# A change to a kernel

A Trainium2 kernel in raw Bass. Each change is traced through the code before it is run; then its result is given, and at the end why.

## The inputs

From the reference program:

~~~python
D_MODEL = 1024
BATCH = 1
SEQ = 512
DEPTH = 1
HEAD_DIM = 64
FOX_HEADS = 4
DIFF_HEADS = 4
DIL_HEADS = 8
FOX_W = FOX_HEADS * HEAD_DIM
DIFF_W = DIFF_HEADS * HEAD_DIM
DIL_W = DIL_HEADS * HEAD_DIM
MIX_W = FOX_W + DIFF_W + DIL_W
DIFF_QK_DIM = HEAD_DIM // 2
IN_COLS = 3 * MIX_W + FOX_HEADS
Q_BLOCK = 128
DIL_CONFIGS = ((128, 1), (512, 4), (2048, 16))
MEM_TOKENS = 256
MEM_HEADS = 4
MEM_HEAD_DIM = D_MODEL // MEM_HEADS
D_FF = 2816
CONV_WIDTH = 3
ALPHA = (2 * DEPTH) ** 0.25
BETA = (8 * DEPTH) ** -0.25
LN_EPS = 1e-5
NEG_INF = -1e30
FORGET_BIAS_INIT = 3.0
kernel_name = 'hybrid_fox_diff_dilated_postnorm_decoder'
_drawn_inputs = setup_inputs
def setup_inputs(seed: int = 0) -> dict:
    key = jax.random.key(seed)
    ks = jax.random.split(key, 24)
    f32 = jnp.float32
    nrm = lambda k, shape, scale: jax.random.normal(k, shape, f32) * scale
    gain = lambda k, shape: 1.0 + 0.02 * jax.random.normal(k, shape, f32)
    return {
        'x': jax.random.normal(ks[0], (BATCH, SEQ, D_MODEL), f32),
        'mem': jax.random.normal(ks[1], (BATCH, MEM_TOKENS, D_MODEL), f32),
        'w_in': nrm(ks[2], (DEPTH, D_MODEL, IN_COLS), D_MODEL ** -0.5),
        'b_f': FORGET_BIAS_INIT + nrm(ks[3], (DEPTH, FOX_HEADS), 0.1),
        'lambda_q1': nrm(ks[4], (DEPTH, DIFF_QK_DIM), 0.1),
        'lambda_k1': nrm(ks[5], (DEPTH, DIFF_QK_DIM), 0.1),
        'lambda_q2': nrm(ks[6], (DEPTH, DIFF_QK_DIM), 0.1),
        'lambda_k2': nrm(ks[7], (DEPTH, DIFF_QK_DIM), 0.1),
        'diff_norm_g': gain(ks[8], (DEPTH, HEAD_DIM)),
        'w_o': nrm(ks[9], (DEPTH, MIX_W, D_MODEL), MIX_W ** -0.5 * BETA),
        'ln1_g': gain(ks[10], (DEPTH, D_MODEL)),
        'ln1_b': nrm(ks[11], (DEPTH, D_MODEL), 0.02),
        'w_mq': nrm(ks[12], (DEPTH, D_MODEL, D_MODEL), D_MODEL ** -0.5),
        'w_mkv': nrm(ks[13], (DEPTH, D_MODEL, 2 * D_MODEL), D_MODEL ** -0.5),
        'w_mo': nrm(ks[14], (DEPTH, D_MODEL, D_MODEL), D_MODEL ** -0.5 * BETA),
        'ln2_g': gain(ks[15], (DEPTH, D_MODEL)),
        'ln2_b': nrm(ks[16], (DEPTH, D_MODEL), 0.02),
        'w_up': nrm(ks[17], (DEPTH, D_MODEL, 2 * D_FF), D_MODEL ** -0.5),
        'conv_w': nrm(ks[18], (DEPTH, CONV_WIDTH, 1, 2 * D_FF), CONV_WIDTH ** -0.5),
        'conv_b': nrm(ks[19], (DEPTH, 2 * D_FF), 0.02),
        'w_down': nrm(ks[20], (DEPTH, D_FF, D_MODEL), D_FF ** -0.5 * BETA),
        'ln3_g': gain(ks[21], (DEPTH, D_MODEL)),
        'ln3_b': nrm(ks[22], (DEPTH, D_MODEL), 0.02),
    }
def setup_inputs(seed=0):
    import zlib
    import numpy as np
    out = dict(_drawn_inputs(seed))
    spreads = {}
    factors = {'b_f': 64.0,
     'lambda_q1': 5.396,
     'lambda_k1': 6.806,
     'lambda_q2': 8.0,
     'lambda_k2': 8.0,
     'diff_norm_g': 23.374,
     'ln1_g': 2.785,
     'ln1_b': 2.704,
     'ln2_g': 2.726,
     'ln2_b': 2.734,
     'conv_b': 6.616,
     'ln3_g': 7.534,
     'ln3_b': 7.754}
    for name, (base, spread) in spreads.items():
        noise = np.random.default_rng([zlib.crc32(name.encode()), seed]).standard_normal(out[name].shape)
        drawn = base * np.exp(spread * noise) if base else spread * noise
        out[name] = __import__('jax').numpy.asarray(drawn.astype(out[name].dtype))
    for name, factor in factors.items():
        out[name] = (out[name] * factor).astype(out[name].dtype)
    return out
~~~

## The kernel

This version passes the check below. Parts that the changes do not touch are left out, as marked.

~~~python
from contextlib import ExitStack
import numpy as np
import concourse.bass as bass
from concourse import mybir
F32 = mybir.dt.float32
F32R = mybir.dt.float32r
I32 = mybir.dt.int32
ALU = mybir.AluOpType
ACT = mybir.ActivationFunctionType
AX = mybir.AxisListType
P = 128
SEQ = 512
D = 1024
MEM = 256
HD = 64
FOX, DIFF, DIL = 4, 4, 8
FOX_W, DIFF_W, DIL_W = FOX * HD, DIFF * HD, DIL * HD
HEADS = FOX + DIFF + DIL
D_FF = 2816
MEM_HEADS = 4
TT = SEQ // P
KT = D // P
MT = MEM // P
FT = D_FF // P
UNIT = 2048
HALF = 512
ALPHA = 2.0 ** 0.25
LN_EPS = 1e-5
NEG = -1e30
BIG = 3e38
LAM_INIT = 0.2
N_SLOPES = DIFF + DIL
SLOPES = [float(np.float32(2.0 ** (-8.0 * j / N_SLOPES))) for j in range(1, N_SLOPES + 1)]
DIFF_SLOPES = SLOPES[::N_SLOPES // DIFF]
DIL_SLOPES = [s for j, s in enumerate(SLOPES) if j % (N_SLOPES // DIFF)]
PHASES = [("qk", "fm", 8, 2), ("v", "tm", 4, 4), ("mv", "tm", 4, 2), ("wo", "tm", 4, 4),
# ... lines 37 to 43 left out
N_UNITS = _u
DOWN_KT = [2, 4, 4, 4, 4, 4]
DOWN_K0 = [0, 2, 6, 10, 14, 18]
def chunks_through(phase, n):
    return CHUNK0[phase] + CHUNKS[phase] * n
HEAD_ORDER = [FOX + h for h in range(DIFF)] + list(range(FOX)) + list(range(FOX + DIFF, HEADS))
STEPS = [(hp, i) for hp in range(HEADS) for i in range(TT)]
N_STEPS = len(STEPS)
def is_diff(hp):
    return hp < DIFF
def is_fox(hp):
    return DIFF <= hp < DIFF + FOX
def maps_of(s):
    return [2 * s, 2 * s + 1] if is_diff(STEPS[s][0]) else [DIFF * TT + s]
N_MAPS = maps_of(N_STEPS - 1)[-1] + 1
def bias_item(s):
    hp, i = STEPS[s]
    if is_diff(hp):
        return hp
    if is_fox(hp):
        return DIFF + (hp - DIFF) * TT + i
    return DIFF + FOX * TT + hp - DIFF - FOX
N_ITEMS = bias_item(N_STEPS - 1) + 1
LAST_MAP_OF_ITEM = [max(maps_of(s)[-1] for s in range(N_STEPS) if bias_item(s) == n) for n in range(N_ITEMS)]
HEAD_BLOCKS = TT * (TT + 1) // 2
def prob_place(m):
    s = next(t for t in range(N_STEPS) if m in maps_of(t))
    hp, i = STEPS[s]
    slot = maps_of(s).index(m) if is_diff(hp) else (hp - DIFF) % 2
    before = s - TT if is_diff(hp) or hp == DIFF else s - 2 * TT
    return (slot * HEAD_BLOCKS + i * (i + 1) // 2) * P, before
FILL = 3
FILL_STARTS = [2, 11, 40, 49]
FILL_STEPS = 3 * KT // FILL
AHEAD = 2
PAIR_LAG = 10
TURN_OF_STEP, TURN_OF_PAIR = {}, {}
# ... lines 81 to 84 left out
STEP_OF_TURN = {t: s for s, t in TURN_OF_STEP.items()}
PAIR_OF_TURN = {t: p for p, t in TURN_OF_PAIR.items()}
S_BANKS = [4, 5, 0]
FILL_BANK = 1
T_BANKS = [6, 7]
O_BANKS = [2, 3]
def qk_place(hp, j):
    head = HEAD_ORDER[hp]
    if is_diff(hp):
        h = head - FOX
        return 4 + h // 2, 6 + h // 2, (h % 2) * HD + j * HD // 2, HD // 2
    if is_fox(hp):
        return head // 2, 2 + head // 2, (head % 2) * HD, HD
    g = head - FOX - DIFF
    tile = 8 + 4 * (g // 4) + (g % 4) // 2
    return tile, tile + 2, (g % 2) * HD, HD
def build_layer(nc, x, mem, w_in, b_f, lq1, lk1, lq2, lk2, diff_g, w_o, ln1_g, ln1_b, w_mq, w_mkv,
# ... lines 102 to 105 left out
    def sb(name, shape, dt=F32, stack=ctx):
        return stack.enter_context(nc.sbuf_tensor(name, shape, dt))
    def sem(name):
        return ctx.enter_context(nc.semaphore(name))
    with ctx:
        x_tok = sb("x_tok", [P, TT, D])
        act_hi = sb("act_hi", [P, KT, SEQ], F32R)
        act_lo = sb("act_lo", [P, KT, SEQ], F32R)
# ... lines 114 to 128 left out
        mem_v = sb("mem_v", [P, MT, D], F32, memory_memory)
# ... lines 130 to 152 left out
        xq_t = sb("xq_t", [P, KT, SEQ], F32, cross)
        xp = sb("xp", [P, 4, MEM], F32, cross)
        xp_t = sb("xp_t", [P, 2, MT, SEQ], F32, cross)
        x_neg_max = sb("x_neg_max", [P, MEM_HEADS * TT], F32, cross)
# ... lines 157 to 162 left out
        ps = ctx.enter_context(nc.psum_tensor("ps", [P, 8, HALF], F32))
# ... lines 164 to 167 left out
        def rms_t(p):
            return qk_t[:, 4 + p, :]
# ... lines 170 to 226 left out
        o_lo_done = sem("o_lo_done")
        res_done = [sem(f"res_done{n}") for n in range(3)]
# ... lines 229 to 239 left out
        x_exp_done = sem("x_exp_done")
# ... lines 241 to 244 left out
        xo_hi_done = sem("xo_hi_done")
        xo_lo_done = sem("xo_lo_done")
        tap2_done = sem("tap2_done")
        tap1_done = sem("tap1_done")
        conv_done = sem("conv_done")
# ... lines 250 to 252 left out
        gate_lo_done = sem("gate_lo_done")
# ... lines 254 to 261 left out
        def fm_src(w, c0, n):
            return w[0].rearrange("(k p) c -> p k c", p=P)[:, :, bass.ds(c0, n)]
        def tm_src(w, k0, nk, c0, n):
            return w[0].rearrange("(k p) c -> p k c", p=P)[:, k0:k0 + nk, bass.ds(c0, n)]
        def fm_slot(t, s):
            return t[:, s, :].rearrange("p (k c) -> p k c", k=KT)
        def tm_slot(t, s, nk=4):
            return t[:, s, 0:nk * HALF].rearrange("p (k c) -> p k c", k=nk)
        doubled = [UNIT0["v"], UNIT0["v"] + 1]
        def loaded_value(u):
            return 16 * (u // 2 + 1 + sum(1 for d in doubled if d % 2 == u % 2 and d <= u))
        FQ, FK, FV, FF = 0, FOX_W, 2 * FOX_W, 3 * FOX_W
        DQ = FF + FOX
        DK, DV = DQ + DIFF_W, DQ + 2 * DIFF_W
        CQ = DQ + 3 * DIFF_W
        CK, CV = CQ + DIL_W, CQ + 2 * DIL_W
        block = ctx.enter_context(nc.Block())
        @block.sync
        def _(sp):
            def load(u, dst, src, last_wait=None):
                if u >= 2:
                    sp.wait_ge(split_done, u - 1)
                sp.dma_start(dst, src).then_inc(raw_loaded[u % 2], 16)
            def load_tm_halves(phase, w, c0):
                for h in range(2):
                    for k in range(2):
                        load(UNIT0[phase] + 2 * h + k, tm_slot(raw, k), tm_src(w, 4 * k, 4, c0 + HALF * h, HALF))
            sp.dma_start(x_tok[:, 0, :], x[0, 0:P, :]).then_inc(x_loaded[0], 16)
            for t in range(1, TT):
                sp.dma_start(x_tok[:, t, :], x[0, t * P:(t + 1) * P, :]).then_inc(x_loaded[t], 16)
            for n, c in enumerate([FQ, FK, DQ, DK, CQ, CK, CQ + 256, CK + 256]):
                load(n, fm_slot(raw, n % 2), fm_src(w_in, c, 256))
            for k in range(2):
                load(UNIT0["v"] + k, tm_slot(raw, k)[:, :, 0:FOX_W], tm_src(w_in, 4 * k, 4, FV, FOX_W))
                sp.dma_start(tm_slot(raw, k)[:, :, FOX_W:HALF],
                             tm_src(w_in, 4 * k, 4, DV, DIFF_W)).then_inc(raw_loaded[k], 16)
            for k in range(2):
                load(UNIT0["v"] + 2 + k, tm_slot(raw, k), tm_src(w_in, 4 * k, 4, CV, HALF))
            load_tm_halves("mv", w_mkv, D)
            load_tm_halves("wo", w_o, 0)
            sp.wait_ge(scored, N_MAPS)
            sp.dma_start(side_gain[:, 0, :], ln1_g.to_broadcast([P, D])).then_inc(gains_loaded[0], 16)
            sp.dma_start(side_gain[:, 1, :], ln1_b.to_broadcast([P, D])).then_inc(gains_loaded[0], 16)
            load_tm_halves("mk", w_mkv, 0)
            for n in range(4):
                load(UNIT0["mq"] + n, fm_slot(raw, n % 2), fm_src(w_mq, 256 * n, 256))
            sp.wait_ge(ln_applied[0], TT)
            sp.dma_start(side_gain[:, 0, :], ln2_g.to_broadcast([P, D])).then_inc(gains_loaded[1], 16)
            sp.dma_start(side_gain[:, 1, :], ln2_b.to_broadcast([P, D])).then_inc(gains_loaded[1], 16)
            load_tm_halves("mo", w_mo, 0)
            u0 = UNIT0["up"]
            with sp.Fori(0, FT // 2) as t:
                for s in range(2):
                    sp.wait_ge(split_done, 2 * t + (u0 + s - 1))
                    sp.dma_start(fm_slot(raw, s), fm_src(w_up, 256 * t + s * D_FF, 256)).then_inc(raw_loaded[s], 16)
            u0 = UNIT0["down"]
            with sp.Fori(0, 2) as h:
                for n in range(6):
                    sp.wait_ge(split_done, 6 * h + (u0 + n - 1))
                    sp.dma_start(tm_slot(raw, n % 2, DOWN_KT[n]),
                                 tm_src(w_down, DOWN_K0[n], DOWN_KT[n], HALF * h, HALF)).then_inc(raw_loaded[n % 2], 16)
            sp.wait_ge(gate_lo_done, 2 + FT)
            sp.dma_start(side_gain[:, 0, :], ln3_g.to_broadcast([P, D])).then_inc(gains_loaded[2], 16)
            sp.dma_start(side_gain[:, 1, :], ln3_b.to_broadcast([P, D])).then_inc(gains_loaded[2], 16)
            for t in range(TT):
                sp.wait_ge(ln_applied[2], t + 1)
                sp.dma_start(out[0, t * P:(t + 1) * P, :], x_tok[:, t, :]).then_inc(stored, 16)
            sp.wait_ge(stored, 16 * TT)
        @block.gpsimd
        def _(pool):
# ... lines 332 to 345 left out
            def split(u, s, free_chunks, n=UNIT):
                pool.wait_ge(raw_loaded[s], loaded_value(u))
                if free_chunks is not None:
                    pool.wait_ge(dense_done, free_chunks)
                pool.tensor_scalar(w_hi[:, s, 0:n], raw[:, s, 0:n], 1.0, 0.0, ALU.mult, ALU.add).then_inc(hi_split, 1)
                pool.wait_ge(hi_split, u + 1)
                pool.tensor_tensor(w_lo[:, s, 0:n], raw[:, s, 0:n], w_hi[:, s, 0:n].bitcast(F32),
                                   ALU.subtract).then_inc(split_done, 1)
# ... lines 354 to 357 left out
            def split_units(first, last):
                for u in range(first, last):
                    split(u, u % 2, chunks_to[u - 1] if u >= 2 else None)
# ... lines 361 to 409 left out
            with pool.Fori(0, 2) as h:
                for n in range(6):
# ... lines 412 to 416 left out
                    pool.tensor_scalar(w_hi[:, s, 0:w], raw[:, s, 0:w], 1.0, 0.0, ALU.mult,
                                       ALU.add).then_inc(hi_split, 1)
                    pool.wait_ge(hi_split, rounded)
                    pool.tensor_tensor(w_lo[:, s, 0:w], raw[:, s, 0:w], w_hi[:, s, 0:w].bitcast(F32),
                                       ALU.subtract).then_inc(split_done, 1)
        @block.tensor
        def _(pe):
            PASSES = [(w_hi, act_hi), (w_hi, act_lo), (w_lo, act_hi)]
            def fm_unit(s, done_value, bank, bank_free, act_parts=(act_hi, act_lo), width=SEQ):
                a_hi, a_lo = act_parts
                pe.wait_ge(split_done, done_value)
                for q in range(2):
                    bank_free(q)
                    for k in range(KT):
                        for n, (w, a) in enumerate([(w_hi, a_hi), (w_hi, a_lo), (w_lo, a_hi)]):
                            mm = pe.matmul(ps[:, bank + q, 0:width], fm_slot(w, s)[:, k, q * P:(q + 1) * P],
                                           a[:, k, 0:width], start=(k == 0 and n == 0),
                                           stop=(k == KT - 1 and n == 2))
                    mm.then_inc(dense_done, 1)
            def tm_unit(s, done_value, a_hi, a_lo, k0, nk, first, last, bank_free, tiles):
                pe.wait_ge(split_done, done_value)
                for t in range(tiles):
                    if first:
                        bank_free(t)
                    for k in range(nk):
                        for n, (w, a) in enumerate([(w_hi, a_hi), (w_hi, a_lo), (w_lo, a_hi)]):
                            mm = pe.matmul(ps[:, t, :], a[:, k0 + k, t * P:(t + 1) * P], tm_slot(w, s, nk)[:, k, :],
                                           start=(first and k == 0 and n == 0),
                                           stop=(last and k == nk - 1 and n == 2))
                    mm.then_inc(dense_done, 1)
            def tm_phase(phase, evac, a_hi=act_hi, a_lo=act_lo, tiles=TT):
                pe.sem_inc(evac, tiles)
                with pe.Fori(0, 2) as h:
                    for k in range(2):
                        tm_unit(k, 2 * h + (UNIT0[phase] + k + 1), a_hi, a_lo, 4 * k, 4, k == 0, k == 1,
                                lambda t: pe.wait_ge(evac, tiles * h + (t + 1)), tiles)
            def fm_phase(phase, evac, pairs):
                pe.sem_inc(evac, 4)
                with pe.Fori(0, pairs) as t:
                    for s in range(2):
                        fm_unit(s, 2 * t + (UNIT0[phase] + s + 1), 2 * s,
                                lambda q, s=s: pe.wait_ge(evac, 4 * t + (2 * s + q + 1)))
            pe.wait_ge(ident_made, 1)
            for n in range(2 * TT):
# ... lines 461 to 465 left out
                for k in range(4):
                    mm = pe.transpose(ps[:, 4 + n % 4, k * P:(k + 1) * P],
                                      x_tok[:, t, (4 * g + k) * P:(4 * g + k + 1) * P], ident[:, :])
                mm.then_inc(x_turned, 1)
            pe.wait_ge(x_lo_done, 2 * TT)
            pe.wait_ge(gate_chain, 2)
            for k in range(KT):
                for n, (w, a) in enumerate([(wff_hi, act_hi), (wff_hi, act_lo), (wff_lo, act_hi)]):
                    mm = pe.matmul(ps[0:FOX, 4, :], w[:, k, :], a[:, k, :], start=(k == 0 and n == 0),
                                   stop=(k == KT - 1 and n == 2))
            mm.then_inc(ff_summed, 1)
            fm_phase("qk", qk_evac, 4)
            pe.wait_ge(gate_chain, 6)
# ... lines 479 to 505 left out
            def scores(s):
                hp, i = STEPS[s]
                for j, m in enumerate(maps_of(s)):
                    if m < 2:
                        pe.wait_ge(forget_k_ready, FOX)
                    if m >= len(S_BANKS):
                        pe.wait_ge(scored, m - len(S_BANKS) + 1)
                    tq, tk, r, d = qk_place(hp, j)
                    pe.matmul(ps[:, S_BANKS[m % len(S_BANKS)], 0:(i + 1) * P], qk_t[r:r + d, tq, i * P:(i + 1) * P],
                              qk_t[r:r + d, tk, 0:(i + 1) * P], start=True, stop=True).then_inc(qk_done, 1)
            def turn_bank_free(turn):
                last = turn - 2
                if last in STEP_OF_TURN:
                    pe.wait_ge(prob_t_ready, STEP_OF_TURN[last] + 1)
                elif last in PAIR_OF_TURN:
                    pe.wait_ge(rms_scaled, 2 * PAIR_OF_TURN[last] + 1)
            def turn_probs(s):
                hp, i = STEPS[s]
                turn = TURN_OF_STEP[s]
                turn_bank_free(turn)
                pe.wait_ge(normed, s + 1)
                c, _ = prob_place(maps_of(s)[0])
                for b in range(i + 1):
                    mm = pe.transpose(ps[:, T_BANKS[turn % 2], b * P:(b + 1) * P],
                                      prob[:, c + b * P:c + (b + 1) * P], ident[:, :])
                mm.then_inc(turned, 1)
            def weigh_values(s):
                hp, i = STEPS[s]
                head = HEAD_ORDER[hp]
                pe.wait_ge(prob_t_ready, s + 1)
                if i == 0 and hp % 2 == 0 and hp >= 4:
                    pe.wait_ge(o_lo_done, hp // 2 - 1)
                r = (hp % 2) * HD
                for b in range(i + 1):
                    mm = pe.matmul(ps[r:r + HD, O_BANKS[hp // 2 % 2], i * P:(i + 1) * P],
                                   v_tok[:, b, head * HD:(head + 1) * HD], prob_t[:, s % 2, b * P:(b + 1) * P],
                                   start=(b == 0), stop=(b == i))
                mm.then_inc(pv_done, 1)
            def sum_squares(p):
                turn = TURN_OF_PAIR[p]
                turn_bank_free(turn)
                pe.wait_ge(ones_made, 3)
                pe.wait_ge(squared, p + 1)
                pe.matmul(ps[:, T_BANKS[turn % 2], :], head_ones[:, :], rms_t(p), start=True,
                          stop=True).then_inc(rms_summed, 1)
            def fill(k):
                for n, first in enumerate(FILL_STARTS):
# ... lines 553 to 563 left out
                    if k == first + FILL_STEPS - 1:
                        mm.then_inc(mv_half, 1) if t == 0 else mm.then_inc(dense_done, 2 * CHUNKS["mv"])
            for s in range(AHEAD + 1):
                scores(s)
# ... lines 568 to 577 left out
            def turn_z(n):
                pe.wait_ge(z_ready[n], TT)
                for k in range(KT):
                    if k >= 4:
                        pe.wait_ge([y_by_act, y_by_vec][k % 2][n], k // 2 - 1)
                    for t in range(TT):
                        mm = pe.transpose(ps[:, 4 + k % 4, t * P:(t + 1) * P], x_tok[:, t, k * P:(k + 1) * P],
                                          ident[:, :])
                    mm.then_inc(z_turned[n], 1)
            pe.wait_ge(o_lo_done, HEADS // 2)
            tm_phase("wo", res_done[0])
            pe.wait_ge(res_done[0], 4 + 8)
            tm_phase("mk", mk_evac, mem_hi, mem_lo, MT)
            turn_z(0)
            pe.wait_ge(mk_evac, MT + 4)
            for n in range(4):
                pe.wait_ge([y_by_act, y_by_vec][n % 2][0], n // 2 + 3)
                for f in range(2):
                    for m in range(MT):
                        c = (2 * n + f) * P
                        mm = pe.transpose(ps[:, 4 + n, (2 * f + m) * P:(2 * f + m + 1) * P],
                                          mem_k[:, m, c:c + P], ident[:, :])
                mm.then_inc(mk_turned, 1)
            pe.wait_ge(z_lo_done[0], KT)
            fm_phase("mq", mq_evac, 2)
            def x_scores(c):
                h, i = c // TT, c % TT
                if c == 0:
                    pe.wait_ge(mq_evac, 4 + KT)
                    pe.wait_ge(mk_ready, 4)
                if c >= 2:
                    pe.wait_ge(x_exp_done, c - 1)
                for f in range(2):
                    mm = pe.matmul(ps[:, 4 + c % 2, 0:MEM], xq_t[:, 2 * h + f, i * P:(i + 1) * P],
                                   mem_kt[:, 2 * h + f, :], start=(f == 0), stop=(f == 1))
                mm.then_inc(xs_done, 1)
            def x_turn(c):
                if c % 2 == 0 and c >= 4:
                    pe.wait_ge(xp_t_ready, c // 2 - 1)
                pe.wait_ge(x_scaled, c + 1)
                for m in range(MT):
                    mm = pe.transpose(ps[:, 6 + (c // 2) % 2, ((c % 2) * MT + m) * P:((c % 2) * MT + m + 1) * P],
                                      xp[:, c % 4, m * P:(m + 1) * P], ident[:, :])
                mm.then_inc(xp_turned, 1)
            def x_weigh(h):
                pe.wait_ge(xp_t_ready, 2 * h + 2)
                for f in range(2):
                    if h >= 2:
                        pe.wait_ge(xo_lo_done, 2 * (h - 2) + f + 1)
                    for m in range(MT):
                        c = (2 * h + f) * P
                        mm = pe.matmul(ps[:, 2 * (h % 2) + f, :], mem_v[:, m, c:c + P], xp_t[:, h % 2, m, :],
                                       start=(m == 0), stop=(m == MT - 1))
                    mm.then_inc(xo_done, 1)
            N_X = MEM_HEADS * TT
            x_scores(0)
            x_scores(1)
            for c in range(N_X + 2):
                if c + 2 < N_X:
                    x_scores(c + 2)
                if c < N_X:
                    x_turn(c)
                if c >= TT + 1 and (c - TT - 1) % TT == 0:
                    x_weigh((c - TT - 1) // TT)
            pe.wait_ge(xo_lo_done, KT)
            tm_phase("mo", res_done[1])
            turn_z(1)
            pe.wait_ge(z_lo_done[1], KT)
            pe.wait_ge(res_done[1], 4 + 8)
            fm_phase("up", conv_done, FT // 2)
            pe.wait_ge(conv_done, 4 + 2 * FT)
            pe.wait_ge(gate_lo_done, 2 + FT)
            pe.sem_inc(res_done[2], 4)
            with pe.Fori(0, 2) as h:
                for n in range(6):
                    tm_unit(n % 2, 6 * h + (UNIT0["down"] + n + 1), gate_hi, gate_lo, DOWN_K0[n], DOWN_KT[n],
                            n == 0, n == 5, lambda t: pe.wait_ge(res_done[2], 4 * h + (t + 1)), TT)
        @block.scalar
        def _(act):
            steps = [0]
            def chain(ins):
                steps[0] += 1
                ins.then_inc(act_step, 1)
                act.wait_ge(act_step, steps[0])
            act.dma_start(wff[:, :, :], fm_src(w_in, FF, FOX)).then_inc(gate_w_loaded, 16)
            act.dma_start(bf_col[:, :], b_f.rearrange("a h -> h a")).then_inc(gate_w_loaded, 16)
            for r in range(3):
                act.dma_start(side_rows[0:2 * FT, r, :],
                              conv_w[0, r].rearrange("a (j p) -> (a j) p", p=P)).then_inc(rows_loaded, 16)
            act.dma_start(side_rows[0:2 * FT, 3, :], conv_b[0].rearrange("(j p) -> j p", p=P)).then_inc(rows_loaded, 16)
            for r, v in enumerate([ln1_g, ln1_b, ln2_g, ln2_b]):
                act.dma_start(side_rows[0:KT, 4 + r, :], v[0].rearrange("(j p) -> j p", p=P)).then_inc(rows_loaded, 16)
# ... lines 670 to 712 left out
            def exps(s):
                hp, i = STEPS[s]
                for j, m in enumerate(maps_of(s)):
                    act.wait_ge(scored, m + 1)
                    c, _ = prob_place(m)
                    row = prob[:, c:c + (i + 1) * P]
                    act.activation(row, row, ACT.Exp, bias=neg_max[:, m:m + 1], scale=-1.0,
                                   accum_out=den[:, j, s:s + 1]).then_inc(exp_done, 1)
            def keep_probs(s):
                hp, i = STEPS[s]
                turn = TURN_OF_STEP[s]
                act.wait_ge(turned, s + 1)
                if s >= 2:
                    act.wait_ge(pv_done, s - 1)
                w = (i + 1) * P
                act.activation(prob_t[:, s % 2, 0:w], ps[:, T_BANKS[turn % 2], 0:w], ACT.Copy).then_inc(prob_t_ready, 1)
            def square(p):
                act.wait_ge(pv_done, 8 * (p + 1))
                act.activation(rms_t(p), ps[:, O_BANKS[p % 2], :], ACT.Square).then_inc(squared, 1)
            def find_rms(p):
                act.wait_ge(rms_summed, p + 1)
                act.wait_ge(eps_set, 1)
                act.activation(rms_t(p), ps[:, T_BANKS[TURN_OF_PAIR[p] % 2], :], ACT.Ln, scale=1.0 / HD,
                               bias=eps[:, :]).then_inc(rms_scaled, 1)
                act.wait_ge(rms_scaled, 2 * p + 1)
                act.activation(rms_t(p), rms_t(p), ACT.Exp, scale=-0.5).then_inc(rms_scaled, 1)
            def output_high(p):
                if is_diff(2 * p):
                    act.wait_ge(o_rmsed, p + 1)
                    src = rms_t(p)
                else:
                    act.wait_ge(pv_done, 8 * (p + 1))
                    src = ps[:, O_BANKS[p % 2], :]
                act.activation(act_hi[:, HEAD_ORDER[2 * p] // 2, :], src, ACT.Copy).then_inc(o_hi_done, 1)
# ... lines 747 to 771 left out
            def ln_rstd(n):
                for t in range(TT):
                    act.wait_ge(var_ready[n], t + 1)
                    chain(act.activation(ln_var[:, t:t + 1], mean_var[:, t, 1:2], ACT.Ln, bias=eps[:, :]))
                    act.activation(rstd[:, t:t + 1], ln_var[:, t:t + 1], ACT.Exp, scale=-0.5).then_inc(rstd_ready[n], 1)
            def ln_high(n):
                def apply(k):
                    act.wait_ge(z_turned[n], k + 1)
                    if k >= 4:
                        act.wait_ge(z_lo_done[n], k - 3)
                    act.activation(scratch[:, k % 4, :], ps[:, 4 + k % 4, :], ACT.Identity,
                                   scale=ln_cols[:, 2 * n, k:k + 1], bias=ln_cols[:, 2 * n + 1, k:k + 1])\
                       .then_inc(y_by_act[n], 1)
                apply(0)
                for k in range(KT):
                    if k % 2 == 1 and k + 1 < KT:
                        apply(k + 1)
                    act.wait_ge([y_by_act, y_by_vec][k % 2][n], k // 2 + 1)
                    act.activation(act_hi[:, k, :], scratch[:, k % 4, :], ACT.Copy).then_inc(z_hi_done[n], 1)
            ln_rstd(0)
            for n in range(2 * MT):
                h, t = n // MT, n % MT
                act.wait_ge(dense_done, chunks_through("mk", 2 * h + 1) + t + 1)
                act.activation(mem_k[:, t, HALF * h:HALF * (h + 1)], ps[:, t, :], ACT.Copy).then_inc(mk_evac, 1)
            ln_high(0)
            for n in range(4):
                act.wait_ge(mk_turned, n + 1)
                act.activation(mem_kt[:, 2 * n:2 * n + 2, :], ps[:, 4 + n, :].rearrange("p (f m) -> p f m", f=2),
                               ACT.Copy).then_inc(mk_ready, 1)
            for n in range(KT):
                act.wait_ge(dense_done, CHUNK0["mq"] + n + 1)
                act.activation(xq_t[:, n, :], ps[:, n % 4, :], ACT.Copy, scale=(D // MEM_HEADS) ** -0.5)\
                   .then_inc(mq_evac, 1)
            N_X = MEM_HEADS * TT
            def x_exp(c):
                act.wait_ge(x_maxed, c + 1)
                if c >= 4:
                    act.wait_ge(xp_turned, c - 3)
                act.activation(xp[:, c % 4, :], ps[:, 4 + c % 2, 0:MEM], ACT.Exp, bias=x_neg_max[:, c:c + 1],
                               accum_out=x_den[:, c:c + 1]).then_inc(x_exp_done, 1)
            def x_keep(pair):
                h, i = pair // 2, 2 * (pair % 2)
                act.wait_ge(xp_turned, 2 * pair + 2)
                if h >= 2:
                    act.wait_ge(xo_done, 2 * (h - 1))
                for t in range(2):
                    ins = act.activation(xp_t[:, h % 2, :, (i + t) * P:(i + t + 1) * P],
                                         ps[:, 6 + pair % 2, t * MT * P:(t + 1) * MT * P]
                                         .rearrange("p (m q) -> p m q", m=MT), ACT.Copy)
                ins.then_inc(xp_t_ready, 1)
            def xo_high(h):
                for f in range(2):
                    act.wait_ge(xo_done, 2 * h + f + 1)
                    act.activation(act_hi[:, 2 * h + f, :], ps[:, 2 * (h % 2) + f, :], ACT.Copy).then_inc(xo_hi_done, 1)
            x_exp(0)
            for c in range(N_X + 2):
                if c + 1 < N_X:
                    x_exp(c + 1)
                if c < N_X and c % 2 == 1:
                    x_keep(c // 2)
                if c >= TT + 1 and (c - TT - 1) % TT == 0:
                    xo_high((c - TT - 1) // TT)
            ln_rstd(1)
            ln_high(1)
# ... lines 836 to 838 left out
            with act.Fori(0, FT // 2) as t:
                def tap2(q, tile0):
                    act.wait_ge(dense_done, 4 * t + (CHUNK0["up"] + q + 1))
                    if q < 2:
                        act.wait_ge(gelu_done, 2 * t + (q + 1))
                    else:
                        act.wait_ge(gated, 2 * t + (q - 1))
                    act.wait_ge(cols_ready, 2)
                    act.activation(scratch[:, q, :], ps[:, q, :], ACT.Identity,
                                   scale=conv_cols[:, 2, bass.ds(2 * t + tile0, 1)],
                                   bias=conv_cols[:, 3, bass.ds(2 * t + tile0, 1)]).then_inc(tap2_done, 1)
                tap2(0, 0)
                tap2(1, 1)
                for q in range(2):
                    act.wait_ge(conv_done, 4 * t + (4 + q + 1))
                    act.wait_ge(gated, 2 * t + (q + 1))
                    act.activation(side[:, q, :], scratch[:, q, :], ACT.Gelu_apprx_tanh).then_inc(gelu_done, 1)
# ... lines 856 to 864 left out
        def _(vec):
            steps = [0]
            def chain(ins):
                steps[0] += 1
                ins.then_inc(vec_step, 1)
                vec.wait_ge(vec_step, steps[0])
            def sub_hi(dst, src, hi):
                return vec.tensor_tensor(dst, src, hi.bitcast(F32), ALU.subtract)
# ... lines 873 to 887 left out
            def mask_chain(ins):
                masks[0] += 1
                ins.then_inc(mask_step, 1)
                vec.wait_ge(mask_step, masks[0])
# ... lines 892 to 950 left out
            def mix(s):
                hp, i = STEPS[s]
                m0, m1 = maps_of(s)
                w = (i + 1) * P
                vec.wait_ge(exp_done, m1 + 1)
                chain(vec.reciprocal(mix_s[:, 0, s:s + 1], den[:, 1, s:s + 1]))
                chain(vec.scalar_tensor_tensor(mix_s[:, 1, s:s + 1], den[:, 0, s:s + 1], mix_s[:, 0, s:s + 1],
                                               lam_s[:, 5:6], ALU.mult, ALU.mult))
                c0, c1 = prob_place(m0)[0], prob_place(m1)[0]
                vec.scalar_tensor_tensor(prob[:, c0:c0 + w], prob[:, c1:c1 + w], mix_s[:, 1, s:s + 1],
                                         prob[:, c0:c0 + w], ALU.mult, ALU.add).then_inc(mixed, 1)
            def norm(s):
                hp, i = STEPS[s]
                c, _ = prob_place(maps_of(s)[0])
                row = prob[:, c:c + (i + 1) * P]
                vec.wait_ge(mixed, s + 1) if is_diff(hp) else vec.wait_ge(exp_done, maps_of(s)[0] + 1)
                chain(vec.reciprocal(den[:, 0, s:s + 1], den[:, 0, s:s + 1]))
                vec.tensor_scalar(row, row, den[:, 0, s:s + 1], None, ALU.mult).then_inc(normed, 1)
            def scale_pair(p):
                vec.wait_ge(rms_scaled, 2 * p + 2)
                vec.scalar_tensor_tensor(rms_t(p), ps[:, O_BANKS[p % 2], :], diff_gain[:, :], rms_t(p),
                                         ALU.mult, ALU.mult).then_inc(o_rmsed, 1)
            def output_low(p):
                src = rms_t(p) if is_diff(2 * p) else ps[:, O_BANKS[p % 2], :]
                kt = HEAD_ORDER[2 * p] // 2
                vec.wait_ge(o_hi_done, p + 1)
                sub_hi(act_lo[:, kt, :], src, act_hi[:, kt, :]).then_inc(o_lo_done, 1)
            for s in range(AHEAD):
                score(s)
# ... lines 980 to 987 left out
                    scale_pair((k - PAIR_LAG) // 8)
                if k % 8 == (PAIR_LAG + 2) % 8 and (k - PAIR_LAG) // 8 in TURN_OF_PAIR:
                    output_low((k - PAIR_LAG) // 8)
                if k % 8 == 1 and k >= 9 and not is_diff(2 * ((k - 1) // 8 - 1)):
                    output_low((k - 1) // 8 - 1)
            output_low(HEADS // 2 - 1)
            def add_residual(n, phase, units, h, t, inside):
                x_half = x_tok[:, t, HALF * h:HALF * (h + 1)]
                vec.wait_ge(dense_done, chunks_through(phase, units * h + units - 1) + t + 1)
                vec.scalar_tensor_tensor(x_half, x_half, ALPHA, ps[:, t, :], ALU.mult, ALU.add).then_inc(res_done[n], 1)
                vec.wait_ge(res_done[n], TT + TT * h + t + 1)
                chain(vec.bn_stats(stats[:, t, h, :], x_half))
            def find_var(n, t):
                vec.bn_aggr(mean_var[:, t, :], stats[:, t, :, :].rearrange("p a b -> p (a b)")).then_inc(var_ready[n], 1)
            def layer_norm(n, phase):
                for t in range(TT):
                    add_residual(n, phase, 2, 0, t, 0)
                def normalise(t):
                    vec.wait_ge(rstd_ready[n], t + 1)
                    vec.tensor_scalar(x_tok[:, t, :], x_tok[:, t, :], mean_var[:, t, 0:1], rstd[:, t:t + 1],
                                      ALU.subtract, ALU.mult).then_inc(z_ready[n], 1)
                for t in range(TT):
                    add_residual(n, phase, 2, 1, t, 0)
                    find_var(n, t)
                    if t >= 1:
                        normalise(t - 1)
                normalise(TT - 1)
                def apply(k):
                    vec.wait_ge(z_turned[n], k + 1)
                    if k >= 4:
                        vec.wait_ge(z_lo_done[n], k - 3)
                    vec.tensor_scalar(scratch[:, k % 4, :], ps[:, 4 + k % 4, :], ln_cols[:, 2 * n, k:k + 1],
                                      ln_cols[:, 2 * n + 1, k:k + 1], ALU.mult, ALU.add).then_inc(y_by_vec[n], 1)
                apply(1)
                for k in range(KT):
                    if k % 2 == 0 and 2 <= k:
                        apply(k + 1)
                    vec.wait_ge(z_hi_done[n], k + 1)
                    sub_hi(act_lo[:, k, :], scratch[:, k % 4, :], act_hi[:, k, :]).then_inc(z_lo_done[n], 1)
                vec.wait_ge(gains_loaded[n], 32)
                for t in range(TT):
                    chain(vec.tensor_tensor(x_tok[:, t, :], x_tok[:, t, :], side_gain[:, 0, :], ALU.mult))
                    vec.tensor_tensor(x_tok[:, t, :], x_tok[:, t, :], side_gain[:, 1, :], ALU.add)\
                       .then_inc(ln_applied[n], 1)
            layer_norm(0, "wo")
            N_X = MEM_HEADS * TT
            def x_max(c):
                vec.wait_ge(xs_done, c + 1)
                vec.tensor_reduce(x_neg_max[:, c:c + 1], ps[:, 4 + c % 2, 0:MEM], AX.X, ALU.max,
                                  negate=True).then_inc(x_maxed, 1)
            def x_scale(c):
                vec.wait_ge(x_exp_done, c + 1)
                chain(vec.reciprocal(x_rden[:, c:c + 1], x_den[:, c:c + 1]))
                vec.tensor_scalar(xp[:, c % 4, :], xp[:, c % 4, :], x_rden[:, c:c + 1], None, ALU.mult)\
                   .then_inc(x_scaled, 1)
            x_max(0)
            for c in range(N_X + 2):
                if c + 1 < N_X:
                    x_max(c + 1)
                if c < N_X:
                    x_scale(c)
                if c >= TT + 1 and (c - TT - 1) % TT == 0:
                    h = (c - TT - 1) // TT
                    for f in range(2):
                        vec.wait_ge(xo_hi_done, 2 * h + f + 1)
                        sub_hi(act_lo[:, 2 * h + f, :], ps[:, 2 * (h % 2) + f, :], act_hi[:, 2 * h + f, :])\
                           .then_inc(xo_lo_done, 1)
            layer_norm(1, "mo")
            vec.wait_ge(ln_applied[1], TT)
            vec.sem_inc(gate_lo_done, 2)
            with vec.Fori(0, FT // 2) as t:
                def older_taps(q, tile0):
                    vec.wait_ge(tap2_done, 4 * t + (q + 1))
                    vec.scalar_tensor_tensor(scratch[:, q, 1:SEQ], ps[:, q, 0:SEQ - 1],
                                             conv_cols[:, 1, bass.ds(2 * t + tile0, 1)], scratch[:, q, 1:SEQ],
                                             ALU.mult, ALU.add).then_inc(tap1_done, 1)
                    vec.wait_ge(tap1_done, 4 * t + (q + 1))
                    vec.scalar_tensor_tensor(scratch[:, q, 2:SEQ], ps[:, q, 0:SEQ - 2],
                                             conv_cols[:, 0, bass.ds(2 * t + tile0, 1)], scratch[:, q, 2:SEQ],
                                             ALU.mult, ALU.add).then_inc(conv_done, 1)
                for q, tile0 in enumerate([0, 1, FT, FT + 1]):
                    older_taps(q, tile0)
                for q in range(2):
                    vec.wait_ge(gelu_done, 2 * t + (2 + q + 1))
                    vec.wait_ge(conv_done, 4 * t + (4 + q + 3))
                    vec.wait_ge(gate_lo_done, 2 * t + (q + 1))
                    vec.tensor_tensor(side[:, 2 + q, :], side[:, q, :], scratch[:, 2 + q, :], ALU.mult)\
                       .then_inc(gated, 1)
                for q in range(2):
                    vec.wait_ge(gate_hi_done, 2 * t + (q + 1))
                    tile = bass.ds(2 * t + q, 1)
                    vec.tensor_tensor(gate_lo[:, tile, :].rearrange("p a b -> p (a b)"), side[:, 2 + q, :],
                                      gate_hi[:, tile, :].rearrange("p a b -> p (a b)").bitcast(F32),
                                      ALU.subtract).then_inc(gate_lo_done, 1)
            for t in range(TT):
                add_residual(2, "down", 6, 0, t, 0)
            vec.wait_ge(gains_loaded[2], 32)
            for t in range(TT):
                add_residual(2, "down", 6, 1, t, 0)
                find_var(2, t)
                vec.wait_ge(var_ready[2], t + 1)
                chain(vec.scalar_tensor_tensor(x_tok[:, t, :], x_tok[:, t, :], mean_var[:, t, 0:1],
                                               side_gain[:, 0, :], ALU.subtract, ALU.mult))
                vec.wait_ge(rstd_ready[2], t + 1)
                vec.scalar_tensor_tensor(x_tok[:, t, :], x_tok[:, t, :], rstd[:, t:t + 1], side_gain[:, 1, :],
                                         ALU.mult, ALU.add).then_inc(ln_applied[2], 1)
_INS = ["x", "mem", "w_in", "b_f", "lambda_q1", "lambda_k1", "lambda_q2", "lambda_k2", "diff_norm_g", "w_o",
        "ln1_g", "ln1_b", "w_mq", "w_mkv", "w_mo", "ln2_g", "ln2_b", "w_up", "conv_w", "conv_b", "w_down",
        "ln3_g", "ln3_b"]
_OUTS = [((1, SEQ, D), "float32")]
def kernel(**inputs):
# ... lines 1099 to 1104 left out
    for name in _INS:
        a = _np.ascontiguousarray(inputs[name])
        arrays[f"in_{name}_dram"] = a
        args.append(nc.dram_tensor(f"in_{name}_dram", a.shape, _mybir.dt.from_np(a.dtype), kind="ExternalInput").ap())
    for i, (shape, dtype) in enumerate(_OUTS):
        dt = _mybir.dt.from_np(_np.dtype(dtype))
        args.append(nc.dram_tensor(f"out_{i}_dram", shape, dt, kind="ExternalOutput").ap())
# ... lines 1112 to 1115 left out
~~~

## The check

Each version is built for the chip and then run in the instruction-level simulator with its race detector on. The run must end, and the outputs must be finite and agree with the reference within bounds. A version can fail by a data race, a semaphore race, a deadlock, NaN or inf, wrong values, a read of memory that it has not written, or a refusal by the build. The simulator fills memory that was never written with NaN and refuses most reads of bytes that still belong to an earlier tile.

## Change 1, to the kernel above

~~~diff
--- before.py
+++ after.py
@@ -88,6 +88,8 @@
 FILL_BANK = 1
 T_BANKS = [6, 7]
 O_BANKS = [2, 3]
+X_S_BANKS = [4, 5, 2, 3]
+X_AHEAD = 2
 def qk_place(hp, j):
     head = HEAD_ORDER[hp]
     if is_diff(hp):
@@ -433,23 +435,28 @@
                                            a[:, k, 0:width], start=(k == 0 and n == 0),
                                            stop=(k == KT - 1 and n == 2))
                     mm.then_inc(dense_done, 1)
-            def tm_unit(s, done_value, a_hi, a_lo, k0, nk, first, last, bank_free, tiles):
+            def tm_unit(s, done_value, a_hi, a_lo, k0, nk, first, last, bank_free, tiles, bank=0):
                 pe.wait_ge(split_done, done_value)
                 for t in range(tiles):
                     if first:
                         bank_free(t)
                     for k in range(nk):
                         for n, (w, a) in enumerate([(w_hi, a_hi), (w_hi, a_lo), (w_lo, a_hi)]):
-                            mm = pe.matmul(ps[:, t, :], a[:, k0 + k, t * P:(t + 1) * P], tm_slot(w, s, nk)[:, k, :],
+                            out_bank = ps[:, bass.ds(bank + t, 1), :].rearrange("p a b -> p (a b)")
+                            mm = pe.matmul(out_bank, a[:, k0 + k, t * P:(t + 1) * P], tm_slot(w, s, nk)[:, k, :],
                                            start=(first and k == 0 and n == 0),
                                            stop=(last and k == nk - 1 and n == 2))
                     mm.then_inc(dense_done, 1)
-            def tm_phase(phase, evac, a_hi=act_hi, a_lo=act_lo, tiles=TT):
+            def tm_phase(phase, evac, a_hi=act_hi, a_lo=act_lo, tiles=TT, before_last_tile=lambda: None):
                 pe.sem_inc(evac, tiles)
                 with pe.Fori(0, 2) as h:
                     for k in range(2):
+                        def bank_free(t):
+                            if t == tiles - 1:
+                                before_last_tile()
+                            pe.wait_ge(evac, tiles * h + (t + 1))
                         tm_unit(k, 2 * h + (UNIT0[phase] + k + 1), a_hi, a_lo, 4 * k, 4, k == 0, k == 1,
-                                lambda t: pe.wait_ge(evac, tiles * h + (t + 1)), tiles)
+                                bank_free, tiles)
             def fm_phase(phase, evac, pairs):
                 pe.sem_inc(evac, 4)
                 with pe.Fori(0, pairs) as t:
@@ -584,8 +591,8 @@
                         mm = pe.transpose(ps[:, 4 + k % 4, t * P:(t + 1) * P], x_tok[:, t, k * P:(k + 1) * P],
                                           ident[:, :])
                     mm.then_inc(z_turned[n], 1)
-            pe.wait_ge(o_lo_done, HEADS // 2)
-            tm_phase("wo", res_done[0])
+            pe.wait_ge(o_lo_done, HEADS // 2 - 1)
+            tm_phase("wo", res_done[0], before_last_tile=lambda: pe.wait_ge(o_lo_done, HEADS // 2))
             pe.wait_ge(res_done[0], 4 + 8)
             tm_phase("mk", mk_evac, mem_hi, mem_lo, MT)
             turn_z(0)
@@ -605,10 +612,10 @@
                 if c == 0:
                     pe.wait_ge(mq_evac, 4 + KT)
                     pe.wait_ge(mk_ready, 4)
-                if c >= 2:
-                    pe.wait_ge(x_exp_done, c - 1)
+                if c >= 4:
+                    pe.wait_ge(x_exp_done, c - 3)
                 for f in range(2):
-                    mm = pe.matmul(ps[:, 4 + c % 2, 0:MEM], xq_t[:, 2 * h + f, i * P:(i + 1) * P],
+                    mm = pe.matmul(ps[:, X_S_BANKS[c % 4], 0:MEM], xq_t[:, 2 * h + f, i * P:(i + 1) * P],
                                    mem_kt[:, 2 * h + f, :], start=(f == 0), stop=(f == 1))
                 mm.then_inc(xs_done, 1)
             def x_turn(c):
@@ -622,19 +629,19 @@
             def x_weigh(h):
                 pe.wait_ge(xp_t_ready, 2 * h + 2)
                 for f in range(2):
-                    if h >= 2:
-                        pe.wait_ge(xo_lo_done, 2 * (h - 2) + f + 1)
+                    if h >= 1:
+                        pe.wait_ge(xo_lo_done, 2 * (h - 1) + f + 1)
                     for m in range(MT):
                         c = (2 * h + f) * P
-                        mm = pe.matmul(ps[:, 2 * (h % 2) + f, :], mem_v[:, m, c:c + P], xp_t[:, h % 2, m, :],
+                        mm = pe.matmul(ps[:, f, :], mem_v[:, m, c:c + P], xp_t[:, h % 2, m, :],
                                        start=(m == 0), stop=(m == MT - 1))
                     mm.then_inc(xo_done, 1)
             N_X = MEM_HEADS * TT
-            x_scores(0)
-            x_scores(1)
+            for c in range(X_AHEAD + 1):
+                x_scores(c)
             for c in range(N_X + 2):
-                if c + 2 < N_X:
-                    x_scores(c + 2)
+                if c + X_AHEAD + 1 < N_X:
+                    x_scores(c + X_AHEAD + 1)
                 if c < N_X:
                     x_turn(c)
                 if c >= TT + 1 and (c - TT - 1) % TT == 0:
@@ -645,13 +652,12 @@
             pe.wait_ge(z_lo_done[1], KT)
             pe.wait_ge(res_done[1], 4 + 8)
             fm_phase("up", conv_done, FT // 2)
-            pe.wait_ge(conv_done, 4 + 2 * FT)
-            pe.wait_ge(gate_lo_done, 2 + FT)
-            pe.sem_inc(res_done[2], 4)
             with pe.Fori(0, 2) as h:
                 for n in range(6):
+                    pe.wait_ge(gate_lo_done, 2 + DOWN_K0[n] + DOWN_KT[n])
                     tm_unit(n % 2, 6 * h + (UNIT0["down"] + n + 1), gate_hi, gate_lo, DOWN_K0[n], DOWN_KT[n],
-                            n == 0, n == 5, lambda t: pe.wait_ge(res_done[2], 4 * h + (t + 1)), TT)
+                            n == 0, n == 5, lambda t: pe.wait_ge(conv_done, 2 * FT * h + (t + 1)), TT,
+                            4 - 4 * h)
         @block.scalar
         def _(act):
             steps = [0]
@@ -807,7 +813,7 @@
                 act.wait_ge(x_maxed, c + 1)
                 if c >= 4:
                     act.wait_ge(xp_turned, c - 3)
-                act.activation(xp[:, c % 4, :], ps[:, 4 + c % 2, 0:MEM], ACT.Exp, bias=x_neg_max[:, c:c + 1],
+                act.activation(xp[:, c % 4, :], ps[:, X_S_BANKS[c % 4], 0:MEM], ACT.Exp, bias=x_neg_max[:, c:c + 1],
                                accum_out=x_den[:, c:c + 1]).then_inc(x_exp_done, 1)
             def x_keep(pair):
                 h, i = pair // 2, 2 * (pair % 2)
@@ -822,11 +828,12 @@
             def xo_high(h):
                 for f in range(2):
                     act.wait_ge(xo_done, 2 * h + f + 1)
-                    act.activation(act_hi[:, 2 * h + f, :], ps[:, 2 * (h % 2) + f, :], ACT.Copy).then_inc(xo_hi_done, 1)
-            x_exp(0)
+                    act.activation(act_hi[:, 2 * h + f, :], ps[:, f, :], ACT.Copy).then_inc(xo_hi_done, 1)
+            for c in range(X_AHEAD):
+                x_exp(c)
             for c in range(N_X + 2):
-                if c + 1 < N_X:
-                    x_exp(c + 1)
+                if c + X_AHEAD < N_X:
+                    x_exp(c + X_AHEAD)
                 if c < N_X and c % 2 == 1:
                     x_keep(c // 2)
                 if c >= TT + 1 and (c - TT - 1) % TT == 0:
@@ -991,23 +998,24 @@
                 if k % 8 == 1 and k >= 9 and not is_diff(2 * ((k - 1) // 8 - 1)):
                     output_low((k - 1) // 8 - 1)
             output_low(HEADS // 2 - 1)
-            def add_residual(n, phase, units, h, t, inside):
+            def add_residual(n, phase, units, h, t, bank=0):
                 x_half = x_tok[:, t, HALF * h:HALF * (h + 1)]
                 vec.wait_ge(dense_done, chunks_through(phase, units * h + units - 1) + t + 1)
-                vec.scalar_tensor_tensor(x_half, x_half, ALPHA, ps[:, t, :], ALU.mult, ALU.add).then_inc(res_done[n], 1)
-                vec.wait_ge(res_done[n], TT + TT * h + t + 1)
+                vec.scalar_tensor_tensor(x_half, x_half, ALPHA, ps[:, bank + t, :], ALU.mult, ALU.add).then_inc(res_done[n], 1)
+                credits = TT if n < 2 else 0
+                vec.wait_ge(res_done[n], credits + TT * h + t + 1)
                 chain(vec.bn_stats(stats[:, t, h, :], x_half))
             def find_var(n, t):
                 vec.bn_aggr(mean_var[:, t, :], stats[:, t, :, :].rearrange("p a b -> p (a b)")).then_inc(var_ready[n], 1)
             def layer_norm(n, phase):
                 for t in range(TT):
-                    add_residual(n, phase, 2, 0, t, 0)
+                    add_residual(n, phase, 2, 0, t)
                 def normalise(t):
                     vec.wait_ge(rstd_ready[n], t + 1)
                     vec.tensor_scalar(x_tok[:, t, :], x_tok[:, t, :], mean_var[:, t, 0:1], rstd[:, t:t + 1],
                                       ALU.subtract, ALU.mult).then_inc(z_ready[n], 1)
                 for t in range(TT):
-                    add_residual(n, phase, 2, 1, t, 0)
+                    add_residual(n, phase, 2, 1, t)
                     find_var(n, t)
                     if t >= 1:
                         normalise(t - 1)
@@ -1033,24 +1041,25 @@
             N_X = MEM_HEADS * TT
             def x_max(c):
                 vec.wait_ge(xs_done, c + 1)
-                vec.tensor_reduce(x_neg_max[:, c:c + 1], ps[:, 4 + c % 2, 0:MEM], AX.X, ALU.max,
+                vec.tensor_reduce(x_neg_max[:, c:c + 1], ps[:, X_S_BANKS[c % 4], 0:MEM], AX.X, ALU.max,
                                   negate=True).then_inc(x_maxed, 1)
             def x_scale(c):
                 vec.wait_ge(x_exp_done, c + 1)
                 chain(vec.reciprocal(x_rden[:, c:c + 1], x_den[:, c:c + 1]))
                 vec.tensor_scalar(xp[:, c % 4, :], xp[:, c % 4, :], x_rden[:, c:c + 1], None, ALU.mult)\
                    .then_inc(x_scaled, 1)
-            x_max(0)
+            for c in range(X_AHEAD):
+                x_max(c)
             for c in range(N_X + 2):
-                if c + 1 < N_X:
-                    x_max(c + 1)
+                if c + X_AHEAD < N_X:
+                    x_max(c + X_AHEAD)
                 if c < N_X:
                     x_scale(c)
                 if c >= TT + 1 and (c - TT - 1) % TT == 0:
                     h = (c - TT - 1) // TT
                     for f in range(2):
                         vec.wait_ge(xo_hi_done, 2 * h + f + 1)
-                        sub_hi(act_lo[:, 2 * h + f, :], ps[:, 2 * (h % 2) + f, :], act_hi[:, 2 * h + f, :])\
+                        sub_hi(act_lo[:, 2 * h + f, :], ps[:, f, :], act_hi[:, 2 * h + f, :])\
                            .then_inc(xo_lo_done, 1)
             layer_norm(1, "mo")
             vec.wait_ge(ln_applied[1], TT)
@@ -1080,10 +1089,10 @@
                                       gate_hi[:, tile, :].rearrange("p a b -> p (a b)").bitcast(F32),
                                       ALU.subtract).then_inc(gate_lo_done, 1)
             for t in range(TT):
-                add_residual(2, "down", 6, 0, t, 0)
+                add_residual(2, "down", 6, 0, t, 4)
             vec.wait_ge(gains_loaded[2], 32)
             for t in range(TT):
-                add_residual(2, "down", 6, 1, t, 0)
+                add_residual(2, "down", 6, 1, t)
                 find_var(2, t)
                 vec.wait_ge(var_ready[2], t + 1)
                 chain(vec.scalar_tensor_tensor(x_tok[:, t, :], x_tok[:, t, :], mean_var[:, t, 0:1],
~~~

### Trace

1. The hunks, in order.
 - Constants `X_S_BANKS = [4, 5, 2, 3]` and `X_AHEAD = 2`.
 - `tm_unit` gains `bank`; its output becomes `ps[:, bass.ds(bank + t, 1), :]`, rearranged to two dims. `tm_phase` gains `before_last_tile`.
 - "wo" starts at `o_lo_done` 7, with 8 awaited only before its last tile.
 - `x_scores` rotates over four banks and waits for `x_exp_done` c-3.
 - `x_weigh` uses banks 0 and 1 only and waits for `xo_lo_done` from h = 1; the PE prologue issues three scores.
 - Down: two waits and a `sem_inc` go; per-unit `gate_lo_done` waits come; banks are 4 - 4*h; credits come from `conv_done`.
 - `x_exp`, `xo_high`, `x_max` and the `xo_lo` subtraction change banks; the ACT and DVE lookahead becomes two.
 - `add_residual` takes a bank and no credits for n = 2; down calls use bank 4, then 0.

2. `tm_unit` output. For "wo", "mk" and "mo", bank is 0, so t selects bank t as before. The shape is [128, 512] fp32, one 2 KiB bank. For down, h = 0 gives 4..7 and h = 1 gives 0..3, all in bounds. A register-held PSUM start is possible on this chip: the Trainium skill (PSUM page) describes register-held output offsets for DVE and ACT writes, though not for a matmul, and this output is fp32. The form `ds` plus rearrange over a register already serves `gate_lo`. Whether `4 - 4 * h` is accepted as an expression is builder behaviour; the printed lines use only sums and products. It remains a small uncertainty.

3. Early "wo": does some tile read an unwritten `act_hi` or `act_lo` k-tile? Pair 7 has `HEAD_ORDER[14] // 2` = 7. Unit k = 0 reads k-tiles 0..3 and unit k = 1 reads 4..7. The hook runs in unit 0, before t = 3, since `first` is true there; unit 1 follows in PE order. The wait for 8 therefore precedes every read of k-tile 7. The closing `output_low(HEADS // 2 - 1)` is the last increment, so 7 means pairs 0..6 are complete.

4. Early "wo" banks. Bank 2 belongs to pair 6, covered by count 7, because `output_low` waits for `o_hi_done` and so follows both readers. Bank 3 belongs to pair 7 and is written only after the hook. Bank 0 is `S_BANKS[2]`: its last map is m = 77 of 80. `output_low(6)` sits at k = 57 on DVE, so can count 7 arrive while step 61 is still being scored? It can, but PE has more in its queue before "wo": `weigh_values(63)` waits for `prob_t_ready` 64, which follows `turned` 64, `normed` 64, `exp_done` 80 and `scored` 80. Bank 0 is drained.

5. Bank 1 is the fill bank. Its last fill ends at k = 49 + 8 - 1 = 56. The evacuation of that bank is in left-out lines, so its engine and position are not seen. The step 63 chain of step 4 lies later in the pipeline than k = 56 for both DVE and ACT. No printed line shows a conflict.

6. The hook executes in both h trips; in the second, 8 is already reached. `bank_free` is called in the same iteration that defines it, so its h and tiles are current. Credits of 4, then 8, match `res_done[0]` as before.

7. Cross scores. c = 0,1,2 use banks 4,5,2. The c = 0 waits `mq_evac` 12 and `mk_ready` 4 drain banks 0..3 and 4..7. c = 3 takes bank 3, also covered. c = 4 reuses bank 4 after `x_exp_done` 1, meaning exp 0 finished; it came after `x_maxed` 1, so both readers are done. c = 15 reuses bank 3 after count 12, exp 11. DVE and ACT touch one bank only as max(c), then exp(c).

8. `xp` has four slots. `x_exp(4)` waits for `xp_turned` 1: slot 0 was transposed, hence scaled. `x_exp(15)` waits for 12. With two-step lookahead, is there a cycle? At loop trip c, PE issues scores(c+3), needing exp(c-1); DVE needs scores(c+2) from PE's preceding trip; ACT's `x_exp(c+2)` needs max(c+2) and turn(c-2); DVE's `x_scale(c)` needs exp(c) from ACT trip c-2; turn(c) follows. Every dependence points to an earlier trip or earlier in the same trip. Prologues plus guarded loops cover 0..15 once on each engine.

9. `x_weigh` runs at c = 5, 9, 13, 17. h = 0 writes banks 0 and 1, freed by `mq_evac`. h = 1, f = 0 waits for `xo_lo_done` 1; DVE supplies that in its c = 5 trip. h = 3, f = 1 waits for 6, which is heads 0..2 complete. The subtraction itself waits for `xo_hi_done`, so ACT's read has also finished and the two engines do not share the bank in time. `x_keep` for h = 2 at c = 9 wants `xo_done` 2, from PE trip 5. No loop forms.

10. Into "mo": `xo_lo_done` 8 frees banks 0 and 1. Banks 2 and 3 last held c = 14 and 15; `x_turn(15)` waited for `x_scaled` 16, hence exps 14 and 15. Then `turn_z(1)` in 4..7: scores 12 and 13 are likewise consumed, and `x_weigh(3)` waited for `xp_t_ready` 8, clearing 6 and 7.

11. Down, operands. `gate_lo_done` starts at 2 and gains one per gate tile. n = 0 waits for 2+0+2 = 4, tiles 0 and 1. n = 3 waits for 2+10+4 = 16, tiles 0..13. n = 5 waits for 24, all 22. `gate_lo` follows `gate_hi_done`, so both operands exist. In h = 1 these waits are already met.

12. Down, banks. h = 0 waits for `conv_done` 1..4, met by the initial 4 credits, so these do not protect banks 4..7. What does? PE passed `z_lo_done[1]` 8 before "up"; each such subtraction follows the `apply` that read a bank 4 + k % 4. All eight are done. The `up` matmuls and both conv readers stay in banks 0..3. So h = 0 may overlap the last conv trips.

13. h = 1 uses banks 0..3, waiting for 44+t+1. Conv totals 4 + 11*4 = 48; the final trip makes q = 0 reach 45 and q = 3 reach 48. Tile t thus waits exactly for the last reads of bank t, and ACT's `tap2` precedes them through `tap2_done`.

14. Residuals. h = 0 waits for unit 5 tile t and reads bank 4+t; h = 1 waits for unit 11 and reads bank t. PE never rewrites 4..7 in h = 1, so dropping the `res_done[2]` wait on PE leaves no reuse. Without the PE credits, DVE's own wait becomes 0 + 4h + t + 1: 1..4, then 5..8, matching its increments exactly. For n < 2, the 4 credits remain.

15. Down-phase progress: the splits and raw loads follow `dense_done` and `split_done` in unchanged unit order, and the remaining gate work needs only `up` matmuls already ahead in PE's queue. No cycle appears.

16. Weighing: no printed line yields a fault. The riskiest new access is the down h = 1 write to banks 0..3 while conv may still be finishing, closed by `pe.wait_ge(conv_done, 2 * FT * h + (t + 1))`. Residual doubts are the register-held matmul bank and the unseen fill evacuation. The forecast is a pass.

Verdict before the run: it passes the check (chance of passing: 85 in 100).

### Result

The version passed the check.

## Why change 1 passed

A near version deadlocked:

~~~text
DeadlockException: Deadlock detected!
simulate(): machine quiescent with 17 timeline(s) still parked — deadlock:
  core 0 I-3750: parked on SemWait { wait: SyncWait { sync_type: semaphore, id: 167, ant_name: Some("var_ready2"), wait_mode: sem_ge_imm, wait_value: Some(1), wait_reg: None }, receive_overhead_ns: 8 }
  core 0 I-4951: parked on SemWait { wait: SyncWait { sync_type: semaphore, id: 113, ant_name: Some("gains_loaded2"), wait_mode: sem_ge_imm, wait_value: Some(32), wait_reg: None }, receive_overhead_ns: 11 }
[cut]
~~~

From that version to this one:

~~~diff
--- before.py
+++ after.py
@@ -657,5 +657,5 @@
                     pe.wait_ge(gate_lo_done, 2 + DOWN_K0[n] + DOWN_KT[n])
                     tm_unit(n % 2, 6 * h + (UNIT0["down"] + n + 1), gate_hi, gate_lo, DOWN_K0[n], DOWN_KT[n],
-                            n == 0, n == 5, lambda t: pe.wait_ge(conv_done, (2 * FT) * h + (4 + t)), TT,
+                            n == 0, n == 5, lambda t: pe.wait_ge(conv_done, 2 * FT * h + (t + 1)), TT,
                             4 - 4 * h)
         @block.scalar
~~~

It could most easily have broken in the waits with which the second down half takes banks 0..3, which conv read before it: a count that is never reached stops PE. The line that keeps it right is `lambda t: pe.wait_ge(conv_done, 2 * FT * h + (t + 1))`. The code decides the case: `conv_done` starts at 4 credits and `older_taps` adds 4 in each of 11 trips, ending at 48. The last trip raises it to 45, 46, 47, 48 for q = 0..3, so h = 1 waits for exactly those values, each after the last reads of bank t. At h = 0 it waits for 1..4, met by the credits. The order at h = 1 is also given by an earlier wait: unit n = 5 of h = 0 waits for `gate_lo_done` 24, and DVE's last `gated` multiply, which comes before it, waits for `conv_done` 48.

The near version waited for `(2 * FT) * h + (4 + t)`: 4..7 at h = 0, then 48, 49, 50, 51 at h = 1. Nothing raises `conv_done` past 48, so PE stops at t = 1.

The message names two waits downstream. `var_ready2` needs the h = 1 residuals. `gains_loaded2` stays short likely because SP's remaining down loads wait on `split_done`, which needs Pool splits that wait on `dense_done`, and the gain loads come after them. The cut listing does not show PE's wait, so that link is derived from the code.

The trace in hindsight. Step 13 decided it: 44+t+1 against a total of 48, the same count that the near version overshoots by up to 3. Step 12 gave the h = 0 credits and the reason banks 4..7 are free. Step 14's residual waits, 1..4 then 5..8, also recount correctly.

Step 16 is false in one point: conv cannot still be finishing at the h = 1 write, because PE has by then passed the wait for `gate_lo_done` 24 of step 11, so the `conv_done` wait there needs only to be reachable. Steps 4 and 5 rest on left-out lines: the main PE loop that queues `weigh_values(63)` before "wo", and the evacuation of the fill bank. The pass settles both for this simulator run, and shows that the build accepts `4 - 4 * h` in step 2. A chip run is not run.

To carry over. When a phase takes its bank credits from an earlier phase's semaphore, add up that semaphore's initial credits and all increments, and check that the largest wait does not exceed the total reached and that, for each bank, this wait or an earlier one follows its last read.
